# A change to a kernel

A Trainium2 kernel in Tile for eight cores. Each change is traced through the code before it is run; then its result is given, and at the end why.

## The inputs

From the reference program:

~~~python
D_MODEL = 1024
BATCH = 1
SEQ = 1024
DEPTH = 1
RET_HEADS = 4
RET_DK = 128
RET_DV = 256
RET_CHUNK = 128
GLA_HEADS = 4
GLA_DK = 128
GLA_DV = 256
GLA_RANK = 16
GLA_TAU = 16.0
GLA_LOG_GATE_MIN = -1.0
GLA_CHUNK = 64
SWA_Q_HEADS = 16
SWA_KV_HEADS = 4
SWA_HEAD_DIM = 64
SWA_WINDOW = 128
N_BRANCH = 3
BRANCH_WIDTH = RET_HEADS * RET_DV
D_FF = -(-8 * D_MODEL // (3 * 256)) * 256
NORM_EPS = 1e-6
GN_EPS = 1e-5
IN_SPLITS = (
    RET_HEADS * RET_DK, RET_HEADS * RET_DK, RET_HEADS * RET_DV, RET_HEADS * RET_DV,
    GLA_HEADS * GLA_DK, GLA_HEADS * GLA_DK, GLA_HEADS * GLA_DV, GLA_HEADS * GLA_DV, GLA_RANK,
    SWA_Q_HEADS * SWA_HEAD_DIM, SWA_KV_HEADS * SWA_HEAD_DIM, SWA_KV_HEADS * SWA_HEAD_DIM,
    N_BRANCH * D_MODEL,
)
D_IN = sum(IN_SPLITS)
kernel_name = "hybrid_retnet_gla_swa_gated_block"
_drawn_inputs = setup_float32
def setup_float32(seed: int = 0) -> dict:
    key = jax.random.key(0)
    ks = jax.random.split(key, 17)
    f32 = jnp.float32
    def nrm(k, shape, scale):
        return jax.random.normal(k, shape, f32) * scale
    def gain(k, n):
        return 1.0 + nrm(k, (DEPTH, n), 0.05)
    return {
        'x': nrm(ks[0], (BATCH, SEQ, D_MODEL), 1.0),
        'norm_mix_pre': gain(ks[1], D_MODEL),
        'norm_mix_post': gain(ks[2], D_MODEL),
        'w_in': nrm(ks[3], (DEPTH, D_MODEL, D_IN), D_MODEL ** -0.5),
        'ret_norm_w': gain(ks[4], RET_HEADS * RET_DV),
        'ret_norm_b': nrm(ks[5], (DEPTH, RET_HEADS * RET_DV), 0.02),
        'gla_w_alpha2': nrm(ks[6], (DEPTH, GLA_RANK, GLA_HEADS * GLA_DK), GLA_RANK ** -0.5),
        'gla_b_alpha': nrm(ks[7], (DEPTH, GLA_HEADS * GLA_DK), 0.1),
        'gla_norm_w': gain(ks[8], GLA_HEADS * GLA_DV),
        'attn_sinks': nrm(ks[9], (DEPTH, SWA_Q_HEADS), 0.5),
        'w_branch': nrm(ks[10], (DEPTH, N_BRANCH, BRANCH_WIDTH, D_MODEL), BRANCH_WIDTH ** -0.5),
        'w_out': nrm(ks[11], (DEPTH, D_MODEL, D_MODEL), D_MODEL ** -0.5),
        'norm_ffn_pre': gain(ks[12], D_MODEL),
        'norm_ffn_post': gain(ks[13], D_MODEL),
        'ffn_w_gate': nrm(ks[14], (DEPTH, D_MODEL, D_FF), D_MODEL ** -0.5),
        'ffn_w_up': nrm(ks[15], (DEPTH, D_MODEL, D_FF), D_MODEL ** -0.5),
        'ffn_w_down': nrm(ks[16], (DEPTH, D_FF, D_MODEL), D_FF ** -0.5),
    }
def setup_float32(seed=0):
    import zlib
    import numpy as np
    out = dict(_drawn_inputs(seed))
    spreads = {}
    factors = {'ret_norm_b': 4.897, 'attn_sinks': 3.247}
    for name, (base, spread) in spreads.items():
        noise = np.random.default_rng([zlib.crc32(name.encode()), seed]).standard_normal(out[name].shape)
        drawn = base * np.exp(spread * noise) if base else spread * noise
        out[name] = __import__('jax').numpy.asarray(drawn.astype(out[name].dtype))
    for name, factor in factors.items():
        out[name] = (out[name] * factor).astype(out[name].dtype)
    return out
def setup_inputs():
    return {k: jnp.asarray(v).astype(jnp.bfloat16) for k, v in setup_float32(0).items()}
~~~

## The kernel

This version passes the check below. Parts that the changes do not touch are left out, as marked.

~~~python
# ... lines 1 to 6 stand in the diff
U8 = mybir.dt.int8
ACT = mybir.ActivationFunctionType
ALU = mybir.AluOpType
AX = mybir.AxisListType
S = 1024
D = 1024
NT = 8
KD = 8
DFF = 2816
NF = DFF // 128
NEG = -1.0e30
GROUP = [list(range(8))]
# ... lines 19 to 24 left out
OFF = {}
def _lay(start, items):
    for name, kb in items:
        OFF[name] = int(start)
# ... lines 29 to 35 stand in the diff
_lay(OFF["wbr1"], [("za", 4), ("zm", 4), ("bcum", 4), ("junka", 2), ("junkv", 2)])
_e = _lay(Z1, [("hT", 16), ("wqk", 4), ("wvg", 8), ("wsq", 2), ("wskv", 3.25), ("wgt", 6), ("setup", 0.5)])
assert _e <= Z2
_e = _lay(Z2, [("vt", 4), ("ga_t", 4), ("gb_t", 4), ("sdec", 4), ("edec", 4), ("einv", 4),
               ("L", 8), ("P", 8), ("smask", 2), ("bias", 2), ("AT", 2), ("cmask", 0.5),
               ("sqz", 4), ("svz", 4), ("gaT", 2), ("qdT", 2), ("kiT", 2), ("skT", 2),
# ... lines 42 to 45 left out
_lay(OFF["edec"], [("msgl", 4)])
_lay(OFF["wout"], [("PT", 4)])
_lay(OFF["smask"], [("kit", 2)])
_lay(OFF["gaT"], [("y", 2)])
# ... lines 50 to 59 stand in the diff
    return {
        "ret_norm_w": (None, head),
        "ret_norm_b": (None, head),
        "gla_norm_w": (None, head),
# ... lines 64 to 67 left out
def kernel(tc, ins, outs):
    nc = tc.nc
    out = outs[0]
    pid_sp = nc.sync.partition_id()
    pid_dve = nc.vector.partition_id()
    x = ins["x"][0]
# ... lines 74 to 77 left out
    ):
        small = [SMALL0]
        seen = {}
        def kt(shape, dt, name, bufs=1):
            free = math.prod(shape[1:]) * mybir.dt.size(dt)
            off = OFF.get(name, seen.get(name))
            if off is None:
                off = seen[name] = small[0]
                small[0] += -(-free // 32) * 32 * bufs
                assert small[0] <= SMALL1, (name, small[0])
            return keep.tile(shape, dt, name=name, tag=name, bufs=bufs, offset=off)
        def bank(shape, dt=F32, name="mm", tag="mm", bufs=8):
            return psp.tile(shape, dt, name=name, tag=tag, bufs=bufs)
        wbr = [None, None, None]
        ident = kt([128, 128], BF16, "ident")
        mhalf = kt([128, 8], F32, "mhalf")
        msgg = kt([128, 8, 3, 128], BF16, "msgg")
        msgs = kt([128, 8, 128], BF16, "msgs")
# ... lines 96 to 105 stand in the diff
            tc.manual_schedule(engines={ET.PE, ET.Activation, ET.DVE, ET.Pool, ET.SP}),
            tc.collective(
                replica_groups=GROUP, shared_outs=[rcvg[:], rcvs[:], rcvl[:]], sems=3
# ... lines 109 to 120 stand in the diff
            nc.sync.dma_start(
                out=wskv[:, :, 128:192], in_=w_in[:, :, bass.ds(C_SK + 256 + kv_off, 64)]
            )
            alpha2 = kt([16, 128], BF16, "alpha2")
            nc.sync.dma_start(out=alpha2[:], in_=ins["gla_w_alpha2"][0])
            balpha = kt([128, 1], BF16, "balpha")
            nc.sync.dma_start(out=balpha[:], in_=ins["gla_b_alpha"].rearrange("o p -> p o"))
            lnw = kt([128, 3, 256], BF16, "lnw")
            for i, nm in enumerate(("ret_norm_w", "ret_norm_b", "gla_norm_w")):
                nc.sync.dma_start(out=lnw[:, i, :], in_=ins[nm][0:1, :].to_broadcast([128, 256]))
            sink = kt([128, 2], BF16, "sink")
            nc.sync.dma_start(out=sink[:], in_=ins["attn_sinks"][0:1, :].to_broadcast([128, 2]))
            wsq = kt([128, KD, 128], BF16, "wsq")
            nc.sync.dma_start(out=wsq[:], in_=w_in[:, :, bass.ds(C_SQ + pid_sp * 128, 128)])
# ... lines 135 to 147 left out
            wgt = kt([128, KD, 3, 128], BF16, "wgt")
            nc.sync.dma_start(
                out=wgt[:].rearrange("p k n c -> p k (n c)"),
                in_=w_in[:, :, bass.ds(C_GATE + pid_sp * 384, 384)],
            )
            ones_f = kt([128, 128], BF16, "setup")
            nc.gpsimd.memset(ones_f[:], 1.0)
            nc.gpsimd.memset(mhalf[:], -0.5)
            nc.gpsimd.affine_select(
# ... lines 157 to 166 stand in the diff
            svz = kt([128, 2, NT, 128], BF16, "svz")
            nc.vector.memset(svz[:], 0.0)
            hT = kt([128, KD, S], BF16, "hT")
            ssx = kt([128, NT], F32, "ssx")
# ... lines 171 to 177 stand in the diff
                    jk = kt([128, D], BF16, "junkv")
                    nc.vector.scalar_tensor_tensor(
                        out=jk[:], in0=xs, scalar=1.0, in1=xs, op0=ALU.mult, op1=ALU.mult,
                        accum_out=ssx[:, t : t + 1],
                    )
                nc.gpsimd.tensor_scalar(
                    rsx[:, t : t + 1], ssx[:, t : t + 1], 1.0 / D, 1e-6, ALU.mult, ALU.add
                )
                nc.gpsimd.tensor_tensor(
                    rsx[:, t : t + 1], rsx[:, t : t + 1], mhalf[:, 0:1], ALU.pow
# ... lines 188 to 190 left out
            def flip(half, k):
                ps = bank([128, 512], BF16)
                for j in range(4):
                    nc.tensor.transpose(
                        ps[:, j * 128 : (j + 1) * 128],
# ... lines 196 to 202 stand in the diff
            def proj(lhs_of_k, half, m=128):
                ps = bank([m, 512])
                for k in range(KD):
                    nc.tensor.matmul(
                        ps[:], lhsT=lhs_of_k(k), rhs=hT[:, k, half * 512 : (half + 1) * 512],
                        start=(k == 0), stop=(k == KD - 1),
                    )
                return slice(half * 512, (half + 1) * 512), ps
            gat = kt([128, NT, 16], BF16, "gat")
            def svga(half):
                ps = bank([128, 4, 80])
                for j in range(4):
                    t = half * 4 + j
                    for k in range(KD):
                        nc.tensor.matmul(
                            ps[:, j, :], lhsT=hT[:, k, t * 128 : (t + 1) * 128],
                            rhs=wskv[:, k, 128:208], start=(k == 0), stop=(k == KD - 1),
                        )
                ts = slice(half * 4, half * 4 + 4)
                nc.vector.tensor_copy(gat[:, ts, :], ps[:, :, 64:80])
                nc.scalar.copy(svz[:, 0, ts, 0:64], ps[:, :, 0:64])
                nc.scalar.copy(svz[:, 1, ts, 64:128], ps[:, :, 0:64])
            warm = bank([128, 512])
            for _ in range(13):
                nc.tensor.matmul(warm[:], lhsT=ident[:], rhs=svz[:, 0, 0:4, :], start=True, stop=True)
            for t in range(4):
# ... lines 229 to 267 stand in the diff
            nc.gpsimd.tensor_scalar_mul(hsel[:], cst[:, 0:2], 0.5)
            nc.gpsimd.tensor_copy(wskv[:, :, 64:128], wskv[:, :, 0:64])
            dist_i = kt([128, 256], I32, "dist_i")
# ... lines 271 to 273 left out
            bias = kt([128, 2, 256], F32, "bias")
            for a in range(2):
                nc.gpsimd.tensor_scalar_mul(bias[:, a, :], dist[:], cst[:, 4 + a : 5 + a])
            nc.gpsimd.affine_select(
                out=bias[:], in_=bias[:], pattern=[[0, 2], [-1, 256]],
# ... lines 279 to 298 left out
            AT = kt([128, NT, 128], BF16, "AT")
# ... lines 300 to 308 left out
            def sq_proj(half):
                sl, ps = proj(lambda k: wsq[:, k, :], half)
                nc.scalar.mul(sqz[0:64, 0, sl], ps[0:64, :], 0.125)
                nc.scalar.mul(sqz[64:128, 1, sl], ps[64:128, :], 0.125)
            def sk_proj(half):
                sl, ps = proj(lambda k: wskv[:, k, 0:128], half)
                nc.vector.tensor_copy(skT[:, sl], ps[:])
            sq_proj(0)
            svga(1)
            gaT = kt([16, S], BF16, "gaT")
            pst = bank([16, S], BF16)
            for t in range(NT):
                nc.tensor.transpose(pst[:, t * 128 : (t + 1) * 128], gat[:, t, :], ident[:])
            nc.vector.tensor_copy(gaT[:], pst[:])
            sq_proj(1)
            za = kt([128, S], F32, "za")
            zm = kt([128, S], F32, "zm")
            for half in range(2):
# ... lines 327 to 334 stand in the diff
            sk_proj(1)
            nc.vector.scalar_tensor_tensor(
                out=w_eff[:], in0=lnw[:, 2, :], scalar=hsel[:, 1:2], in1=w_tmp[:],
                op0=ALU.mult, op1=ALU.add,
            )
            vt = kt([128, NT, 256], BF16, "vt")
            ga_t = kt([128, NT, 256], BF16, "ga_t")
            gb_t = kt([128, NT, 256], BF16, "gb_t")
            def vg_proj(t):
                ps = bank([128, 2, 256])
                for k in range(KD):
                    nc.tensor.matmul(
                        ps[:].rearrange("p a c -> p (a c)"),
                        lhsT=hT[:, k, t * 128 : (t + 1) * 128],
                        rhs=wvg[:, k, :, :].rearrange("p a c -> p (a c)"),
                        start=(k == 0), stop=(k == KD - 1),
                    )
                return ps
            def vg_out(t, ps):
                nc.scalar.copy(vt[:, t, :], ps[:, 0, :])
                th = kt([128, 256], BF16, "th", bufs=2)
                nc.scalar.activation(th[:], ps[:, 1, :], ACT.Tanh, scale=0.5)
                gs = kt([128, 256], BF16, "gs", bufs=2)
                nc.vector.scalar_tensor_tensor(
                    out=gs[:], in0=th[:], scalar=1.0, in1=ps[:, 1, :],
                    op0=ALU.add, op1=ALU.mult,
                )
                nc.gpsimd.tensor_mul(ga_t[:, t, :], gs[:], w_eff[:])
                nc.gpsimd.tensor_mul(gb_t[:, t, :], gs[:], b_eff[:])
            class Window:
                def __init__(self, g):
                    self.g = g
                def scores(self):
# ... lines 368 to 373 left out
                    for j in range(4):
# ... lines 375 to 383 left out
                        for a in range(2):
                            i = 2 * j + a
                            nc.vector.tensor_tensor_reduce(
                                out=self.L[:, i, k0:], in0=ps[:, a, k0:], in1=bias[:, a, k0:],
                                scale=1.0, scalar=sink_f[:, a : a + 1], op0=ALU.add, op1=ALU.max,
                                accum_out=self.mx[:, i : i + 1],
# ... lines 390 to 396 left out
                def exps(self, lo, hi):
                    for i in range(lo, hi):
                        k0 = 0 if self.g * 4 + i // 2 > 0 else 128
                        nc.scalar.activation(
                            self.P[:, i, k0:], self.L[:, i, k0:], ACT.Exp,
                            bias=self.nm[:, i : i + 1], accum_out=self.sm[:, i : i + 1],
# ... lines 403 to 405 left out
                def norm(self):
                    nc.vector.tensor_add(self.sm[:], self.sm[:], self.es[:])
                    nc.vector.reciprocal(self.sm[:], self.sm[:])
                    for i in range(8):
                        k0 = 0 if self.g * 4 + i // 2 > 0 else 128
                        nc.vector.tensor_scalar_mul(
                            self.P[:, i, k0:], self.P[:, i, k0:], self.sm[:, i : i + 1]
                        )
                def flip(self):
                    g = self.g
                    self.PT = kt([128, 8, 2, 128], BF16, "PT")
                    for j2 in range(2):
                        pt = bank([128, 4, 2, 128], BF16)
                        for i2 in range(4):
                            i = j2 * 4 + i2
                            for kb in range(2):
                                if g * 4 + i // 2 > 0 or kb == 1:
                                    nc.tensor.transpose(
                                        pt[:, i2, kb, :], self.P[:, i, kb * 128 : (kb + 1) * 128],
                                        ident[:],
                                    )
                        if g == 0 and j2 == 0:
                            nc.scalar.copy(self.PT[:, 0:2, 1, :], pt[:, 0:2, 1, :])
                            nc.scalar.copy(self.PT[:, 2:4, :, :], pt[:, 2:4, :, :])
                        else:
                            nc.scalar.copy(self.PT[:, j2 * 4 : j2 * 4 + 4, :, :], pt[:])
                def values(self):
                    g = self.g
                    po = bank([128, 4, 128])
                    for j in range(4):
                        n = g * 4 + j
                        idx = [(a, kb) for a in range(2) for kb in range(2) if n > 0 or kb == 1]
                        for m, (a, kb) in enumerate(idx):
# ... lines 439 to 442 left out
                            )
                    nc.scalar.copy(msgs[:, g * 4 : (g + 1) * 4, :], po[:])
            w0, w1 = Window(0), Window(1)
# ... lines 446 to 453 stand in the diff
                out=bflat, data0=smask[:].rearrange("p n c -> p (n c)"),
                data1=zm[:], initial=0.0, op0=ALU.mult, op1=ALU.add,
            )
            mid = kt([128, NT], F32, "mid")
            nc.vector.tensor_copy(mid[:], bcum[:, :, 63])
            nc.vector.tensor_sub(
                bcum[:], bcum[:], mid[:].unsqueeze(2).to_broadcast([128, NT, 128])
# ... lines 461 to 463 left out
            w0.exps(0, 4)
            vg_out(0, v0)
            v1 = vg_proj(1)
# ... lines 467 to 484 stand in the diff
                sl, ps = proj(lambda k: wqk[:, k, 1, :], half)
                nc.vector.tensor_mul(kiT[:, sl], ps[:], einv[:, sl])
            def q_proj(half):
                sl, ps = proj(lambda k: wqk[:, k, 0, :], half)
                nc.vector.scalar_tensor_tensor(
                    out=qdT[:, sl], in0=ps[:], scalar=128.0 ** -0.5, in1=edec[:, sl],
                    op0=ALU.mult, op1=ALU.mult,
                )
            k_proj(0)
            w0.values()
            k_proj(1)
            w1.exps(0, 4)
# ... lines 497 to 503 stand in the diff
            st6 = kt([128, NT, 6], F32, "st6")
            mv = kt([128, NT, 2], F32, "mv")
            rs = kt([128, NT], F32, "rs")
            nmr = kt([128, NT], F32, "nmr")
            lin = {"st": None}
            def flip_k():
                pst = bank([128, NT, 128], BF16)
                for c in range(NT):
                    nc.tensor.transpose(pst[:, c, :], kiT[:, c * 128 : (c + 1) * 128], ident[:])
                nc.vector.tensor_copy(kit[:], pst[:])
            def intra(g):
                ps = bank([128, 4, 128])
                for j in range(4):
                    sl = slice((g * 4 + j) * 128, (g * 4 + j + 1) * 128)
                    nc.tensor.matmul(
                        ps[:, j, :], lhsT=kiT[:, sl], rhs=qdT[:, sl], start=True, stop=True
                    )
                nc.vector.copy_predicated(AT[:, g * 4 : (g + 1) * 4, :], cmask[:], ps[:])
            def state(c):
                ps = bank([128, 256])
                nc.tensor.matmul(ps[:], lhsT=kit[:, c, :], rhs=vt[:, c, :], start=True, stop=True)
                st = kt([128, 256], F32, "st", bufs=2)
                if c == 0:
                    nc.vector.tensor_copy(st[:], ps[:])
                else:
                    nc.vector.scalar_tensor_tensor(
                        out=st[:], in0=lin["st"][:], scalar=fs[:, c - 1 : c], in1=ps[:],
                        op0=ALU.mult, op1=ALU.add,
# ... lines 532 to 549 stand in the diff
                nc.vector.scalar_tensor_tensor(
                    out=m2[:], in0=mv[:, cs, 0], scalar=sel_gla, in1=mv[:, cs, 0],
                    op0=ALU.mult, op1=ALU.mult,
                )
                nc.vector.scalar_tensor_tensor(
                    out=m2[:], in0=m2[:], scalar=eps_h, in1=mv[:, cs, 1],
                    op0=ALU.add, op1=ALU.add,
                )
                nc.gpsimd.tensor_tensor(rs[:, cs], m2[:], mhalf[:, 0:2], ALU.pow)
            def head_out(g):
                cs = slice(2 * g, 2 * g + 2)
                nc.vector.scalar_tensor_tensor(
                    out=nmr[:, cs], in0=mv[:, cs, 0], scalar=nsel_ret[:], in1=rs[:, cs],
                    op0=ALU.mult, op1=ALU.mult,
                )
                lin["y", g] = []
                for j in range(2):
                    c = 2 * g + j
                    y = kt([128, 256], BF16, "y", bufs=4)
                    nc.scalar.activation(
                        y[:], lin[g][:, j, :], ACT.Identity,
                        bias=nmr[:, c : c + 1], scale=rs[:, c : c + 1],
                    )
                    nc.vector.tensor_mul(y[:], y[:], ga_t[:, c, :])
                    nc.vector.tensor_add(y[:], y[:], gb_t[:, c, :])
                    lin["y", g].append(y)
            def head_flip(g):
                tp = bank([128, 2, 2, 128], BF16)
# ... lines 578 to 583 left out
            def gates(n, half):
                _, ps = proj(lambda k: wgt[:, k, n, :], half)
                nc.scalar.activation(
                    msgg[:, half * 4 : (half + 1) * 4, n, :],
                    ps[:].rearrange("p (a c) -> p a c", a=4), ACT.Tanh, scale=0.5,
                )
            FG = [(0, 4), (4, 4), (8, 4), (12, 4), (16, 4), (20, 2)]
            wg, wu, wd = {}, {}, {}
            vg = ins["ffn_w_gate"][0].rearrange("(k p) f -> p k f", p=128)
            vu = ins["ffn_w_up"][0].rearrange("(k p) f -> p k f", p=128)
            vd = ins["ffn_w_down"][0].rearrange("(f p) d -> p f d", p=128)
            def load_ffn(i):
                f0, nf = FG[i]
                for d, v_, a in ((wg, vg, "g"), (wu, vu, "u")):
                    d[i] = kt([128, KD, nf * 128], BF16, f"w{a}{i}")
                    yield nc.sync.dma_start(out=d[i][:], in_=v_[:, :, f0 * 128 : (f0 + nf) * 128])
            def load_down(i):
                f0, nf = FG[i]
                wd[i] = kt([128, nf, D], BF16, f"wd{i}")
# ... lines 603 to 617 stand in the diff
            wout = kt([128, KD, D], BF16, "wout")
            nc.sync.dma_start(
                out=wout[:], in_=ins["w_out"][0].rearrange("(k p) d -> p k d", p=128)
# ... lines 621 to 661 stand in the diff
            gates(1, 1)
            head_flip(3)
            incl = cc.remote_dma_broadcast_einops(
                rcvl[:], msgl[:], remote_sem=cc.sems[2], rearrange="R p S b t -> S p R b t"
            )
            incg = cc.remote_dma_broadcast_einops(
                rcvg[:].rearrange("p (r n) t -> p r n t", n=3), msgg[:],
                remote_sem=cc.sems[0], rearrange="R p S n t -> S p R n t",
# ... lines 670 to 673 left out
            tc.add_manual_dep(
                late[0].ins, sent.name,
                mybir.DependencyInfo(mybir.DependencyClass.Sync, mybir.DependencyReason.DATA),
                reason="bulk loads behind the messages",
            )
# ... lines 679 to 794 stand in the diff
~~~

## The check

Each version is built for the chip and then run in the instruction-level simulator with its race detector on. The run must end, and the outputs must be finite and agree with the reference within bounds. A version can fail by a data race, a semaphore race, a deadlock, NaN or inf, wrong values, a read of memory that it has not written, or a refusal by the build. The simulator fills memory that was never written with NaN and refuses most reads of bytes that still belong to an earlier tile. Tile gives a tile its slot at its first write; tiles of one tag take their slots in the order in which the code first writes them, while other ready work may be reordered; a deadlock over slots is found when the kernel is built. The race detector takes semaphore waits and drains, with what follows from them, as order. Queue order serves between TensorE's matmuls and transposes, except in the row-tile case below; on another engine it does not order a compute instruction's write after an earlier compute instruction's read, whatever the distance. It also counts as data races, when nothing orders them, two engines on one PSUM bank and 32-partition quadrant, reads included; two matmuls from different row tiles of one tiling mode into one bank and quadrant; and two Pool instructions in which different Q7 cores both read or both write the same 16 partitions, the cores being counted from each operand's start partition. A wait on an engine's compute instruction covers its earlier compute instructions. Most reads of SBUF or PSUM bytes last written under another tensor's name are refused, padding included.

## Change 1, to the kernel above

~~~diff
--- before.py
+++ after.py
@@ -1,6 +1,7 @@
 import math
 import concourse.bass as bass
 from concourse import mybir
+from concourse.replica_groups import get_cc_xor_peer_info
 F32 = mybir.dt.float32
 BF16 = mybir.dt.bfloat16
 I32 = mybir.dt.int32
@@ -29,7 +30,7 @@
         start += kb * KB
     return int(start)
 _e = _lay(0, [("wbr0", 16), ("wbr2", 16), ("wbr1", 16), ("wout", 16), ("rcvg", 6), ("rcvs", 2),
-              ("rcvl", 4), ("fin", 2), ("xo", 2), ("wpost_b", 2), ("wpre2_b", 2), ("wpost2_b", 2),
+              ("rcvl", 4), ("fin0", 1), ("fin1", 1), ("xo", 2), ("wpost_b", 2), ("wpre2T", 0.03125), ("junk2", 1), ("wpost2_b", 2),
               ("ident", 0.25), ("mhalf", 0.03125), ("eps4", 0.03125), ("eps1", 0.03125)])
 assert _e <= Z1
 _lay(OFF["wout"], [(f"x{i}", 2) for i in range(8)])
@@ -50,10 +51,10 @@
 _lay(OFF["lnw"], [("st", 2)])
 _e = _lay(Z1, [(f"w{a}{i}", 8 if i < 5 else 4) for i in range(6) for a in "gu"])
 assert _e <= ZT
-OFF["every"] = OFF["wg0"]
+_lay(OFF["wg0"], [("every0", 7), ("every1", 7)])
 _lay(0, [(f"wd{i}", 8) for i in range(6)])
 _e = _lay(ZT, [("mT", 2), ("ms", 4), ("mm2", 4), ("yw", 4), ("x1f", 4), ("x1w", 2), ("h2T", 2),
-               ("hid", 5.5), ("sg", 2), ("dg", 0.25), ("n1", 0.0625), ("n2", 0.0625), ("n3", 0.0625)])
+               ("hid", 5.5), ("sg", 2), ("n1", 0.0625), ("n2", 0.0625), ("n3", 0.0625)])
 assert _e <= TOP, _e
 def input_shard_spec():
     head = ("core_b", "hbm")
@@ -96,10 +97,9 @@
         rcvg = kt([128, 24, 128], BF16, "rcvg")
         rcvs = kt([128, 8, 128], BF16, "rcvs")
         rcvl = kt([128, 8, 2, 128], BF16, "rcvl")
-        fin = kt([128, D], BF16, "fin")
         xo = kt([128, D], BF16, "xo")
         wpost_b = kt([128, D], BF16, "wpost_b")
-        wpre2_b = kt([128, D], BF16, "wpre2_b")
+        wpre2T = kt([128, KD], BF16, "wpre2T")
         wpost2_b = kt([128, D], BF16, "wpost2_b")
         ET = mybir.EngineType
         with (
@@ -109,12 +109,13 @@
             ) as cc,
         ):
             xt = [kt([128, D], BF16, f"x{i}") for i in range(NT)]
+            wpre = kt([128, KD], BF16, "wpre")
             for i in range(NT):
                 nc.sync.dma_start(out=xt[i][:], in_=x[i * 128 : (i + 1) * 128, :])
-            wpre = kt([128, KD], BF16, "wpre")
-            nc.sync.dma_start(
-                out=wpre[:], in_=ins["norm_mix_pre"][0].rearrange("(k p) -> p k", p=128)
-            )
+                if i == 3:
+                    nc.sync.dma_start(
+                        out=wpre[:], in_=ins["norm_mix_pre"][0].rearrange("(k p) -> p k", p=128)
+                    )
             wskv = kt([128, KD, 208], BF16, "wskv")
             kv_off = (pid_sp // 2) * 64
             nc.sync.dma_start(out=wskv[:, :, 192:208], in_=w_in[:, :, C_GA : C_GA + 16])
@@ -157,10 +158,6 @@
                 out=ident[:], in_=ones_f[:], pattern=[[-1, 128]],
                 compare_op=ALU.is_equal, fill=0.0, base=0, channel_multiplier=1,
             )
-            wpre_f = kt([128, KD], F32, "wpre_f")
-            balpha_f = kt([128, 1], F32, "balpha_f")
-            nc.gpsimd.tensor_copy(wpre_f[:], wpre[:])
-            nc.gpsimd.tensor_copy(balpha_f[:], balpha[:])
             smask = kt([128, NT, 128], BF16, "smask")
             nc.vector.memset(smask[:], 1.0)
             nc.vector.memset(smask[:, :, 0:1], 0.0)
@@ -171,7 +168,7 @@
             rsx = kt([128, NT], F32, "rsx")
             def square(t):
                 xs = xt[t][:]
-                if t in (0, 2, 4, 5, 7):
+                if t not in (1, 3):
                     jk = kt([128, D], BF16, "junka")
                     nc.scalar.activation(jk[:], xs, ACT.Square, accum_out=ssx[:, t : t + 1])
                 else:
@@ -196,7 +193,7 @@
                         xt[half * 4 + j][:, k * 128 : (k + 1) * 128], ident[:],
                     )
                 dst = hT[:, k, half * 512 : (half + 1) * 512]
-                if k in ((1, 4, 7), (1, 4, 7))[half]:
+                if k in ((6, 7), (1, 4, 7))[half]:
                     nc.scalar.activation(dst, ps[:], ACT.Copy, scale=wpre_f[:, k : k + 1])
                 else:
                     nc.vector.tensor_scalar_mul(dst, ps[:], wpre_f[:, k : k + 1])
@@ -229,39 +226,45 @@
                 square(t)
             for t in range(4):
                 scale_x(t)
+            wpre_f = kt([128, KD], F32, "wpre_f")
+            nc.vector.tensor_copy(wpre_f[:], wpre[:])
             for t in range(4, 8):
                 square(t)
-            for k in range(4):
+            for k in range(3):
                 flip(0, k)
             scale_x(4)
-            for k in range(4, 8):
+            for k in range(3, 6):
                 flip(0, k)
             for t in range(5, 8):
                 scale_x(t)
+            for k in range(6, 8):
+                flip(0, k)
             svga(0)
             for k in range(KD):
                 flip(1, k)
             sqz = kt([128, 2, S], BF16, "sqz")
             nc.gpsimd.memset(sqz[:], 0.0)
-            tab = kt([128, 6, 8], F32, "tab")
+            tab = kt([128, 7, 8], F32, "tab")
             nc.gpsimd.memset(tab[:], 0.0)
             nc.gpsimd.memset(tab[:, 0, 0:4], 1.0)
             nc.gpsimd.memset(tab[:, 1, 4:8], 1.0)
             nc.gpsimd.memset(tab[:, 3, 0:4], 1e-5)
+            nc.gpsimd.memset(tab[:, 6, 0:4], 1e30)
             nc.gpsimd.memset(tab[:, 3, 4:8], 1e-6)
             for h in range(4):
-                nc.gpsimd.memset(tab[:, 2, h : h + 1], math.log1p(-(2.0 ** (-5 - h))))
+                nc.gpsimd.memset(tab[:, 2, h : h + 1], 16.0 * math.log1p(-(2.0 ** (-5 - h))))
             for q in range(16):
                 nc.gpsimd.memset(
                     tab[:, 4 + q % 2, q // 2 : q // 2 + 1], -(2.0 ** (-8.0 * (q + 1) / 16))
                 )
-            cst = kt([128, 6], F32, "cst")
+            cst = kt([128, 7], F32, "cst")
             nc.vector.tensor_copy(
                 cst[:], tab[:, :, bass.ds(pid_dve, 1)].rearrange("p a o -> p (a o)")
             )
-            sel_ret, sel_gla, logg, eps_h = (cst[:, i : i + 1] for i in range(4))
-            selg16 = kt([128, 1], F32, "selg16")
-            nc.gpsimd.tensor_scalar_mul(selg16[:], sel_gla, 1.0 / 16.0)
+            sel_ret, sel_gla, zcap, eps_h = (cst[:, i : i + 1] for i in range(4))
+            zoff = kt([128, 1], F32, "zoff")
+            nc.gpsimd.tensor_copy(zoff[:], balpha[:])
+            nc.gpsimd.tensor_add(zoff[:], zoff[:], cst[:, 6:7])
             nsel_ret = kt([128, 1], F32, "nsel_ret")
             nc.gpsimd.tensor_scalar_mul(nsel_ret[:], sel_ret, -1.0)
             hsel = kt([128, 2], F32, "hsel")
@@ -327,8 +330,8 @@
                 ps = bank([128, 512])
                 sl = slice(half * 512, (half + 1) * 512)
                 nc.tensor.matmul(ps[:], lhsT=alpha2[:], rhs=gaT[:, sl], start=True, stop=True)
-                nc.scalar.activation(za[:, sl], ps[:], ACT.Abs, bias=balpha_f[:])
-                nc.vector.tensor_scalar(zm[:, sl], ps[:], balpha_f[:], 0.0, ALU.add, ALU.min)
+                nc.scalar.activation(za[:, sl], ps[:], ACT.Abs, bias=zoff[:])
+                nc.vector.tensor_scalar(zm[:, sl], ps[:], zoff[:], zcap, ALU.add, ALU.min)
             sk_proj(0)
             nc.scalar.activation(za[:], za[:], ACT.Exp, scale=-1.0)
             nc.scalar.activation(za[:], za[:], ACT.Ln, bias=1.0)
@@ -446,8 +449,7 @@
             w0.scores()
             v0 = vg_proj(0)
             nc.vector.tensor_sub(zm[:], zm[:], za[:])
-            nc.vector.tensor_scalar(zm[:], zm[:], selg16[:], -1.0, ALU.mult, ALU.max)
-            nc.vector.tensor_scalar_add(zm[:], zm[:], logg)
+            nc.vector.tensor_scalar(zm[:], zm[:], 1.0 / 16.0, -1.0, ALU.mult, ALU.max)
             bcum = kt([128, NT, 128], F32, "bcum")
             bflat = bcum[:].rearrange("p n c -> p (n c)")
             nc.vector.tensor_tensor_scan(
@@ -467,18 +469,19 @@
             w0.exps(4, 8)
             vg_out(1, v1)
             v2 = vg_proj(2)
+            vg_out(2, v2)
             edec = kt([128, S], F32, "edec")
             einv = kt([128, S], F32, "einv")
             nc.scalar.activation(einv[:], bflat, ACT.Exp, scale=-1.0)
             w0.norm()
-            vg_out(2, v2)
             v3 = vg_proj(3)
+            vg_out(3, v3)
+            v4 = vg_proj(4)
             nc.scalar.activation(edec[:], bflat, ACT.Exp)
             nc.scalar.activation(fs[:, 0:7], fs[:, 0:7], ACT.Exp)
             w1.scores()
-            vg_out(3, v3)
-            v4 = vg_proj(4)
             w0.flip()
+            vg_out(4, v4)
             kiT = kt([128, S], BF16, "kiT")
             qdT = kt([128, S], BF16, "qdT")
             def k_proj(half):
@@ -497,7 +500,6 @@
             q_proj(0)
             w1.exps(4, 8)
             q_proj(1)
-            w1.norm()
             kit = kt([128, NT, 128], BF16, "kit")
             sdec = kt([128, NT, 256], BF16, "sdec")
             msgl = kt([128, 8, 2, 128], BF16, "msgl")
@@ -532,18 +534,26 @@
                     )
                 lin["st"] = st
                 nc.scalar.activation(sdec[:, c + 1, :], st[:], ACT.Copy, scale=fs[:, c : c + 1])
-            def out_mm(c):
-                if c % 2 == 0:
-                    lin[c // 2] = bank([128, 2, 256])
-                ps = lin[c // 2][:, c % 2, :]
-                nc.tensor.matmul(ps, lhsT=AT[:, c, :], rhs=vt[:, c, :], start=True, stop=(c == 0))
-                if c > 0:
+            def out_mm(g):
+                lin[g] = bank([128, 2, 256])
+                for j in range(2):
+                    c = 2 * g + j
+                    ps = lin[g][:, j, :]
                     nc.tensor.matmul(
-                        ps, lhsT=qdT[:, c * 128 : (c + 1) * 128], rhs=sdec[:, c, :],
-                        start=False, stop=True,
-                    )
-                nc.vector.bn_stats(st6[:, c, :], ps)
-                nc.vector.bn_aggr(mv[:, c, :], st6[:, c, :])
+                        ps, lhsT=AT[:, c, :], rhs=vt[:, c, :], start=True, stop=(c == 0)
+                    )
+                    if c > 0:
+                        nc.tensor.matmul(
+                            ps, lhsT=qdT[:, c * 128 : (c + 1) * 128], rhs=sdec[:, c, :],
+                            start=False, stop=True,
+                        )
+                for j in range(2):
+                    c = 2 * g + j
+                    nc.vector.bn_stats(st6[:, c, :], lin[g][:, j, :])
+                for j in range(2):
+                    c = 2 * g + j
+                    nc.vector.bn_aggr(mv[:, c, :], st6[:, c, :])
+                head_stats(g)
             def head_stats(g):
                 cs = slice(2 * g, 2 * g + 2)
                 m2 = kt([128, 2], F32, "m2", bufs=2)
@@ -603,15 +613,14 @@
                 return nc.sync.dma_start(out=wd[i][:], in_=vd[:, f0 : f0 + nf, :])
             load_branch(1)
             flip_k()
+            w1.norm()
             intra(0)
-            vg_out(4, v4)
             v = vg_proj(5)
             state(0)
             w1.flip()
             vg_out(5, v)
             v = vg_proj(6)
             state(1)
-            out_mm(0)
             intra(1)
             w1.values()
             vg_out(6, v)
@@ -621,41 +630,37 @@
             )
             v = vg_proj(7)
             state(2)
-            out_mm(1)
-            head_stats(0)
+            out_mm(0)
             vg_out(7, v)
             incs = cc.remote_dma_broadcast_einops(
                 rcvs[:], msgs[:], remote_sem=cc.sems[1], rearrange="R p S t -> S p R t"
             )
             nc.sync.dma_start(out=xo[:], in_=x[bass.ds(pid_sp * 128, 128), :])
             for tl, nm in (
-                (wpost_b, "norm_mix_post"), (wpre2_b, "norm_ffn_pre"), (wpost2_b, "norm_ffn_post"),
+                (wpost_b, "norm_mix_post"), (wpost2_b, "norm_ffn_post"),
             ):
                 nc.sync.dma_start(out=tl[:], in_=ins[nm][0:1, :].to_broadcast([128, D]))
+            nc.sync.dma_start(
+                out=wpre2T[:], in_=ins["norm_ffn_pre"][0].rearrange("(k p) -> p k", p=128)
+            )
             list(load_ffn(4))
             list(load_ffn(1))
             gates(2, 0)
             state(3)
-            out_mm(2)
             head_out(0)
+            gates(2, 1)
+            out_mm(1)
             state(4)
-            gates(2, 1)
-            out_mm(3)
-            head_stats(1)
             head_flip(0)
             state(5)
-            out_mm(4)
             gates(0, 0)
+            out_mm(2)
+            head_out(1)
             state(6)
-            out_mm(5)
-            head_out(1)
-            head_stats(2)
+            gates(0, 1)
+            out_mm(3)
             head_flip(1)
-            gates(0, 1)
-            out_mm(6)
-            out_mm(7)
             head_out(2)
-            head_stats(3)
             gates(1, 0)
             head_flip(2)
             head_out(3)
@@ -679,116 +684,173 @@
             cc.wait_inc(cc.sems[1], incs, acquire=[rcvs[:]])
             cc.wait_inc(cc.sems[2], incl, acquire=[rcvl[:]])
             cc.wait_inc(cc.sems[0], incg, acquire=[rcvg[:]])
-        mT = kt([128, KD, 128], BF16, "mT")
-        ms = kt([128, KD, 128], F32, "ms")
-        for n in (2, 0, 1):
-            for half in range(2):
-                ps = bank([128, 4, 128])
-                hs = slice(half * 4, half * 4 + 4)
-                for j in range(4):
-                    db = half * 4 + j
-                    for k in range(KD):
-                        rhs = rcvs[:, k, :] if n == 2 else rcvl[:, n * 4 + k // 2, k % 2, :]
+        with tc.manual_schedule(engines={ET.PE, ET.Activation, ET.DVE, ET.Pool}):
+            mT = kt([128, KD, 128], BF16, "mT")
+            ms = kt([128, KD, 128], F32, "ms")
+            for n in (2, 0, 1):
+                for half in range(2):
+                    ps = bank([128, 4, 128])
+                    hs = slice(half * 4, half * 4 + 4)
+                    for j in range(4):
+                        db = half * 4 + j
+                        for k in range(KD):
+                            rhs = rcvs[:, k, :] if n == 2 else rcvl[:, n * 4 + k // 2, k % 2, :]
+                            nc.tensor.matmul(
+                                ps[:, j, :], lhsT=wbr[n][:, k, db * 128 : (db + 1) * 128], rhs=rhs,
+                                start=(k == 0), stop=(k == KD - 1),
+                            )
+                    gate = rcvg[:, n * 8 + half * 4 : n * 8 + half * 4 + 4, :]
+                    if n == 2:
+                        nc.vector.scalar_tensor_tensor(
+                            out=ms[:, hs, :], in0=gate, scalar=1.0, in1=ps[:],
+                            op0=ALU.add, op1=ALU.mult,
+                        )
+                    else:
+                        mm2 = kt([128, 4, 128], F32, "mm2", bufs=2)
+                        nc.vector.scalar_tensor_tensor(
+                            out=mm2[:], in0=gate, scalar=1.0, in1=ps[:], op0=ALU.add, op1=ALU.mult
+                        )
+                        dst = ms if n == 0 else mT
+                        nc.vector.tensor_add(dst[:, hs, :], ms[:, hs, :], mm2[:])
+            def rstd(halves, eps, name):
+                r = kt([128, 4], F32, name)
+                for h, src in enumerate(halves):
+                    jk = kt([128, 512], BF16, "sg", bufs=2)
+                    nc.scalar.activation(jk[:], src, ACT.Square, accum_out=r[:, h : h + 1])
+                nc.gpsimd.tensor_scalar(r[:, 2:3], r[:, 0:1], 1.0 / D, eps, ALU.mult, ALU.add)
+                nc.gpsimd.tensor_scalar(r[:, 3:4], r[:, 1:2], 1.0 / D, r[:, 2:3], ALU.mult, ALU.add)
+                nc.gpsimd.tensor_tensor(r[:, 3:4], r[:, 3:4], mhalf[:, 0:1], ALU.pow)
+                return r[:, 3:4]
+            x1 = kt([128, 2, 512], F32, "x1f")
+            r1t = kt([128, 4], F32, "n1")
+            nsum = kt([128, 16], F32, "n2")
+            for h in range(2):
+                jk = kt([128, 512], BF16, "sg", bufs=2)
+                nc.scalar.activation(
+                    jk[:], xo[:, h * 512 : (h + 1) * 512], ACT.Square, scale=D ** -0.5,
+                    accum_out=nsum[:, h : h + 1],
+                )
+            nc.gpsimd.tensor_add(nsum[:, 2:3], nsum[:, 0:1], nsum[:, 1:2])
+            yps = [bank([128, 512]) for _ in range(2)]
+            for kh in range(2):
+                for h in range(2):
+                    for k in range(kh * 4, kh * 4 + 4):
                         nc.tensor.matmul(
-                            ps[:, j, :], lhsT=wbr[n][:, k, db * 128 : (db + 1) * 128], rhs=rhs,
+                            yps[h][:], lhsT=mT[:, k, :], rhs=wout[:, k, h * 512 : (h + 1) * 512],
                             start=(k == 0), stop=(k == KD - 1),
                         )
-                gate = rcvg[:, n * 8 + half * 4 : n * 8 + half * 4 + 4, :]
-                if n == 2:
-                    nc.vector.scalar_tensor_tensor(
-                        out=ms[:, hs, :], in0=gate, scalar=1.0, in1=ps[:],
-                        op0=ALU.add, op1=ALU.mult,
-                    )
-                else:
-                    mm2 = kt([128, 4, 128], F32, "mm2", bufs=2)
-                    nc.vector.scalar_tensor_tensor(
-                        out=mm2[:], in0=gate, scalar=1.0, in1=ps[:], op0=ALU.add, op1=ALU.mult
-                    )
-                    dst = ms if n == 0 else mT
-                    nc.vector.tensor_add(dst[:, hs, :], ms[:, hs, :], mm2[:])
-        def rstd(halves, eps, name):
-            r = kt([128, 4], F32, name)
-            for h, src in enumerate(halves):
+            warm = bank([128, 512])
+            for i in range(15):
+                nc.tensor.matmul(
+                    warm[:], lhsT=mT[:, i % 8, :], rhs=wout[:, i % 8, 0:512], start=True, stop=True
+                )
+            yw = []
+            for h in range(2):
+                hs = slice(h * 512, (h + 1) * 512)
                 jk = kt([128, 512], BF16, "sg", bufs=2)
-                nc.scalar.activation(jk[:], src, ACT.Square, accum_out=r[:, h : h + 1])
-            nc.gpsimd.tensor_scalar(r[:, 2:3], r[:, 0:1], 1.0 / D, eps, ALU.mult, ALU.add)
-            nc.gpsimd.tensor_scalar(r[:, 3:4], r[:, 1:2], 1.0 / D, r[:, 2:3], ALU.mult, ALU.add)
-            nc.gpsimd.tensor_tensor(r[:, 3:4], r[:, 3:4], mhalf[:, 0:1], ALU.pow)
-            return r[:, 3:4]
-        x1 = kt([128, 2, 512], F32, "x1f")
-        x1w = kt([128, D], BF16, "x1w")
-        yps = [bank([128, 512]) for _ in range(2)]
-        for kh in range(2):
+                nc.scalar.activation(jk[:], yps[h][:], ACT.Square, accum_out=r1t[:, h : h + 1])
+                yw.append(kt([128, 512], F32, "yw", bufs=2))
+                nc.vector.tensor_mul(yw[h][:], yps[h][:], wpost_b[:, hs])
+                jk = kt([128, 512], BF16, "junk2")
+                nc.vector.scalar_tensor_tensor(
+                    out=jk[:], in0=yw[h][:], scalar=2.0 / D, in1=xo[:, hs], op0=ALU.mult,
+                    op1=ALU.mult, accum_out=nsum[:, 3 + h : 4 + h],
+                )
             for h in range(2):
-                for k in range(kh * 4, kh * 4 + 4):
+                jk = kt([128, 512], BF16, "sg", bufs=2)
+                nc.scalar.activation(
+                    jk[:], yw[h][:], ACT.Square, scale=D ** -0.5, accum_out=nsum[:, 5 + h : 6 + h]
+                )
+            nc.gpsimd.tensor_scalar(r1t[:, 2:3], r1t[:, 0:1], 1.0 / D, 4e-6, ALU.mult, ALU.add)
+            nc.gpsimd.tensor_scalar(
+                r1t[:, 3:4], r1t[:, 1:2], 1.0 / D, r1t[:, 2:3], ALU.mult, ALU.add
+            )
+            r1 = r1t[:, 3:4]
+            nc.gpsimd.tensor_tensor(r1, r1, mhalf[:, 0:1], ALU.pow)
+            nc.vector.tensor_add(nsum[:, 7:9], nsum[:, 3:7:2], nsum[:, 4:7:2])
+            nc.vector.tensor_scalar(
+                nsum[:, 9:10], nsum[:, 8:9], r1, nsum[:, 7:8], ALU.mult, ALU.add
+            )
+            nc.vector.tensor_scalar(
+                nsum[:, 10:11], nsum[:, 9:10], r1, nsum[:, 2:3], ALU.mult, ALU.add
+            )
+            nc.vector.tensor_scalar(nsum[:, 11:12], nsum[:, 10:11], 0.0, 1e-6, ALU.max, ALU.add)
+            r2 = nsum[:, 12:13]
+            nc.gpsimd.tensor_tensor(r2, nsum[:, 11:12], mhalf[:, 0:1], ALU.pow)
+            x1s = kt([128, 2, 512], BF16, "x1w")
+            for h in range(2):
+                hs = slice(h * 512, (h + 1) * 512)
+                nc.vector.scalar_tensor_tensor(
+                    out=x1[:, h, :], in0=yw[h][:], scalar=r1, in1=xo[:, hs], op0=ALU.mult, op1=ALU.add
+                )
+            nc.vector.tensor_scalar_mul(x1s[:, 0, :], x1[:, 0, :], r2)
+            nc.scalar.activation(x1s[:, 1, :], x1[:, 1, :], ACT.Copy, scale=r2)
+            h2T = kt([128, KD, 128], BF16, "h2T")
+            for h in range(2):
+                tp = bank([128, 4, 128], BF16)
+                for j in range(4):
+                    nc.tensor.transpose(tp[:, j, :], x1s[:, h, j * 128 : (j + 1) * 128], ident[:])
+                hs = slice(h * 4, h * 4 + 4)
+                nc.vector.tensor_mul(
+                    h2T[:, hs, :], tp[:], wpre2T[:, hs].unsqueeze(2).to_broadcast([128, 4, 128])
+                )
+            hid = kt([128, NF, 128], BF16, "hid")
+            for i in (4, 1, 0, 2, 3, 5):
+                f0, nf = FG[i]
+                pg = bank([128, 4, 128])
+                pu = bank([128, 4, 128])
+                for w, ps in ((wg[i], pg), (wu[i], pu)):
+                    for j in range(nf):
+                        for k in range(KD):
+                            nc.tensor.matmul(
+                                ps[:, j, :], lhsT=w[:, k, j * 128 : (j + 1) * 128],
+                                rhs=h2T[:, k, :], start=(k == 0), stop=(k == KD - 1),
+                            )
+                sg = kt([128, 512], BF16, "sg", bufs=2)
+                sgv = sg[:].rearrange("p (j t) -> p j t", j=4)
+                nc.scalar.activation(sgv[:, 0:nf, :], pg[:, 0:nf, :], ACT.Silu)
+                nc.vector.tensor_mul(hid[:, f0 : f0 + nf, :], sgv[:, 0:nf, :], pu[:, 0:nf, :])
+            fps = [bank([128, 512]) for _ in range(2)]
+            last = NF - 4
+            for f, h in [(f, h) for f in range(last) for h in range(2)] + [
+                (f, h) for h in range(2) for f in range(last, NF)
+            ]:
+                if True:
                     nc.tensor.matmul(
-                        yps[h][:], lhsT=mT[:, k, :], rhs=wout[:, k, h * 512 : (h + 1) * 512],
-                        start=(k == 0), stop=(k == KD - 1),
-                    )
-        r1 = rstd([p[:] for p in yps], 4e-6, "n1")
-        for h in range(2):
-            hs = slice(h * 512, (h + 1) * 512)
-            yw = kt([128, 512], F32, "yw", bufs=2)
-            nc.vector.tensor_mul(yw[:], yps[h][:], wpost_b[:, hs])
-            nc.vector.scalar_tensor_tensor(
-                out=x1[:, h, :], in0=yw[:], scalar=r1, in1=xo[:, hs], op0=ALU.mult, op1=ALU.add
-            )
-        r2 = rstd([x1[:, h, :] for h in range(2)], 1e-6, "n2")
-        for h in range(2):
-            hs = slice(h * 512, (h + 1) * 512)
-            nc.vector.tensor_mul(x1w[:, hs], x1[:, h, :], wpre2_b[:, hs])
-        for h in range(2):
-            hs = slice(h * 512, (h + 1) * 512)
-            nc.vector.tensor_scalar_mul(x1w[:, hs], x1w[:, hs], r2)
-        h2T = kt([128, KD, 128], BF16, "h2T")
-        for h in range(2):
-            tp = bank([128, 4, 128], BF16)
-            for j in range(4):
-                k = h * 4 + j
-                nc.tensor.transpose(tp[:, j, :], x1w[:, k * 128 : (k + 1) * 128], ident[:])
-            if h == 0:
-                nc.scalar.copy(h2T[:, 0:4, :], tp[:])
-            else:
-                nc.vector.tensor_copy(h2T[:, 4:8, :], tp[:])
-        hid = kt([128, NF, 128], BF16, "hid")
-        for i in (4, 1, 0, 2, 3, 5):
-            f0, nf = FG[i]
-            pg = bank([128, 4, 128])
-            pu = bank([128, 4, 128])
-            for w, ps in ((wg[i], pg), (wu[i], pu)):
-                for j in range(nf):
-                    for k in range(KD):
-                        nc.tensor.matmul(
-                            ps[:, j, :], lhsT=w[:, k, j * 128 : (j + 1) * 128],
-                            rhs=h2T[:, k, :], start=(k == 0), stop=(k == KD - 1),
-                        )
-            sg = kt([128, 512], BF16, "sg", bufs=2)
-            sgv = sg[:].rearrange("p (j t) -> p j t", j=4)
-            nc.scalar.activation(sgv[:, 0:nf, :], pg[:, 0:nf, :], ACT.Silu)
-            nc.vector.tensor_mul(hid[:, f0 : f0 + nf, :], sgv[:, 0:nf, :], pu[:, 0:nf, :])
-        fps = [bank([128, 512]) for _ in range(2)]
-        last = NF - 4
-        for f, h in [(f, h) for f in range(last) for h in range(2)] + [
-            (f, h) for h in range(2) for f in range(last, NF)
-        ]:
-            if True:
-                nc.tensor.matmul(
-                    fps[h][:], lhsT=hid[:, f, :], rhs=wd[f // 4][:, f % 4, h * 512 : (h + 1) * 512],
-                    start=(f == 0), stop=(f == NF - 1),
-                )
-        every = kt([128, 8, D], BF16, "every")
-        with tc.collective(replica_groups=GROUP, shared_outs=[every[:]], sems=1) as cc:
+                        fps[h][:], lhsT=hid[:, f, :], rhs=wd[f // 4][:, f % 4, h * 512 : (h + 1) * 512],
+                        start=(f == 0), stop=(f == NF - 1),
+                    )
+        fin = [kt([128, 512], BF16, f"fin{h}") for h in range(2)]
+        every = [kt([128, 7, 512], BF16, f"every{h}") for h in range(2)]
+        with tc.collective(
+            replica_groups=GROUP, shared_outs=[e[:] for e in every], sems=2
+        ) as cc:
             r3 = rstd([p[:] for p in fps], 1e-6, "n3")
             for h in range(2):
                 hs = slice(h * 512, (h + 1) * 512)
                 fw = kt([128, 512], F32, "yw", bufs=2)
                 nc.vector.tensor_mul(fw[:], fps[h][:], wpost2_b[:, hs])
                 nc.vector.scalar_tensor_tensor(
-                    out=fin[:, hs], in0=fw[:], scalar=r3, in1=x1[:, h, :],
+                    out=fin[h][:], in0=fw[:], scalar=r3, in1=x1[:, h, :],
                     op0=ALU.mult, op1=ALU.add,
                 )
-            inc = cc.remote_dma_broadcast_einops(
-                every[:], fin[:], remote_sem=cc.sems[0], repeat="R p d -> S p R d"
-            )
-            cc.wait_inc(cc.sems[0], inc, acquire=[every[:]])
-            nc.sync.dma_start(out=out[0].rearrange("(r p) d -> p r d", p=128), in_=every[:])
+            for arm in tc.SwitchCoreId([ET.Pool]):
+                rank = arm.logical % 8
+                if rank == 0:
+                    cc.wait_entry_barrier(synchronizes=[])
+                    for h in range(2):
+                        cc.wait_inc(cc.sems[h], 80, acquire=[every[h][:]])
+                else:
+                    peer = get_cc_xor_peer_info(arm.logical, rank, node_id_4=arm.node_id_4)
+                    for h in range(2):
+                        cc.remote_dma(
+                            every[h][:, rank - 1, :], fin[h][:], remote_sem=cc.sems[h],
+                            pid=peer.peer_pid, routing_id=peer.peer_routing_id,
+                            dma_engine_mask=peer.peer_dma_mask,
+                        )
+            for h in range(2):
+                hs = slice(h * 512, (h + 1) * 512)
+                nc.sync.dma_start(out=out[0][0:128, hs], in_=fin[h][:])
+                nc.sync.dma_start(
+                    out=out[0][128:1024, hs].rearrange("(r p) d -> p r d", p=128), in_=every[h][:]
+                )
~~~

### Trace

1. The hunks, in order.
 - Import of `get_cc_xor_peer_info`.
 - Layout: `fin` splits into `fin0`/`fin1`; `wpre2_b` becomes `wpre2T` plus `junk2`; `every` becomes `every0`/`every1` over `wg0`; `dg` goes.
 - `wpre` DMA moves to after `i == 3`; `wpre_f` moves to DVE; `balpha_f` goes.
 - Square and flip engine choices and flip order change.
 - `tab`/`cst` gain a seventh row; `zoff` and `zcap` replace `selg16` and `logg`.
 - `vg_out` calls and `w1.norm()` move.
 - `out_mm` takes a group and calls `head_stats`.
 - The tail enters a manual schedule with a new norm formula (`nsum`).
 - The final broadcast becomes a per-core switch with `remote_dma`, then output DMAs.

2. Space. `wpre2_b` gave 2048 bytes; `wpre2T` (32) plus `junk2` (1024) take 1056, so the first region shrinks by 992. `[128,7,512]` BF16 is 7168 bytes, exactly 7 KiB, twice: 14 KiB over `wg0` (8) and `wu0` (8). `nsum` is 16 × 4 = 64 bytes, exactly the 0.0625 KiB of `n2`. In the small area `tab` grows from 192 to 224 bytes, while `balpha_f` gives back 32 and `zoff` replaces `selg16`. All fit.

3. Is `wpre_f` read before it is written? `flip` takes it from the enclosing scope when called, and `nc.vector.tensor_copy(wpre_f[:], wpre[:])` precedes `flip(0, 0)`. The flips run k = 0–2, 3–5, 6–7, so all of half 0 exists before `svga(0)`. `scale_x(4)` to `scale_x(7)` all precede `flip(1, 0)`. The body of `scale_x` is partly omitted. Nothing is read early.

4. Gate algebra. On cores 0–3, `zoff` is 1e30 + b and `zcap` is 16·log1p(...). `za` becomes 1e30, Exp gives 0, and Ln(1) gives 0. `zm` is the cap, about −0.508 for h = 0; times 1/16 gives −0.0317, above −1. On cores 4–7 `zcap` is 0 from the memset and `zoff` is b, leaving the log-sigmoid over 16, clipped at −1. These equal the old results. Both pointer scalars are FP32, as the Trainium skill's VectorE page requires of two in one instruction. `zoff` is copied, added to `cst[:, 6:7]` and read only afterwards; Tile supplies those waits.

5. Moved `vg_out` calls: each still follows its own `vg_proj`, and v4 is now drained sooner, so fewer banks stay live. `w1.norm()` still follows `w1.exps(4, 8)` and precedes `w1.flip()`, the consumer of P. No engine waits on a later instruction of its own queue.

6. `out_mm(g)`: one bank `[128, 2, 256]` FP32 is 2 KiB. Could j = 1 with `start=True` damage j = 0? The Trainium skill's PSUM page says the first matmul clears bits over the bank, not data; group j = 0 has already finished, so its sums stand. Operands: g = 0 needs `sdec[1]`, written by state(0), and is called after state(2). g = 1 needs 2 and 3, after state(3). g = 2 needs 4 and 5, after state(5). g = 3 needs 6 and 7, after state(6). `vt[:, 7]` comes from `vg_out(7, v)`, before g = 1. Each `head_out(g)` follows `out_mm(g)`, and `y` with four slots is freed by `head_flip(0)` before `head_out(2)`. About four banks are live at most.

7. Tail norm. `nsum` 0 and 1 hold the xo squares over D, 2 their sum; 3 and 4 hold 2/D·yw·xo; 5 and 6 hold yw² over D. `3:7:2` names {3,5} and `4:7:2` names {4,6}, so column 7 is the cross term and 8 the square term. Column 10 is (c8·r1 + c7)·r1 + c2, the mean square of r1·yw + xo. All columns read are written first. ACT and DVE both read `yps[h]`; Tile serializes same-bank pairs of engines. `warm` is only written, by PE in queue order, from complete `mT` and `wout`.

8. `h2T`: after the transpose partition p of block k is feature 128k + p, matching `"(k p) -> p k"` of `wpre2T`, whose DMA is issued in the first section. The multiply has one PSUM input. The result equals the old normalised product apart from rounding.

9. The switch. `rank = arm.logical % 8`. Rank 0 waits for the barrier and then `cc.wait_inc(cc.sems[h], 80, acquire=[every[h][:]])`. Rank r sends `fin[h]` to the peer at logical xor rank. For r = 1 that is core 0; for r = 4, core 0; for r = 7, core 0. Every sender targets core 0, slot r − 1. So core 0 receives all seven slots and no other core receives any.

10. Is 80 the full count? Seven equal increments of 16 would make 112, and 80 is no multiple of 7, so the masks would have to differ in size. `peer.peer_dma_mask` is not printed, and the Trainium skill does not say what increments such a mask gives. This stays open and is not counted as a fault.

11. Who reads `every`? The loop after the switch, `nc.sync.dma_start(out=out[0][128:1024, hs]..., in_=every[h][:])`, lies outside the arms, so all eight cores run it. On core 0 the 7 × 512 columns are filled. On core 3, say, the removed broadcast `every[:], fin[:] ... "R p d -> S p R d"` used to fill that buffer, and now no printed line does: its arm only sends. Could something else write those bytes? They lie at `wg0`/`wu0`, last written there by `load_ffn(0)` under the names `wg0` and `wu0`. Could the acquire cover it? It is in rank 0's arm only, and an acquire moves no data. The read therefore meets bytes last written under another tensor's name, which the check refuses. Even unrefused, rows 128–1023 of those cores' `out` would hold weights.

12. Weighing. Layout, gate algebra, regrouped outputs and the norm formula hold. The count of 80 is only possibly wrong. The read of `every` on cores 1–7 has no writer on any schedule and is the first certain fault. The forecast is a refused read of another tile's data at the output DMA, with the reservation that the builder's treatment of shared outputs on cores that receive nothing is not shown.

Verdict before the run: it reads memory that it has not written, or goes out of bounds (chance of passing: 38 in 100).

### Result

The version read memory that it had not written, or went out of bounds.

~~~text
concourse.bass_interp.WorkerFailure: Worker process crashed during simulation: 2 (exit code 1), 4 (exit code 1), 6 (exit code 1), 7 (exit code 1), 8 (exit code 1)
Worker 2 raised RuntimeError: Attempt to read data for sbuf tensor every0_1909 (id: 189) accessed memory that's potentially conflicting with
- wg0_1145 (line 89, id: 145)
(The other workers' errors are in this exception's `raised`, and on stderr.)
~~~

## Why change 1 failed

Another version passed the same check. Against the failing version:

~~~diff
--- before.py
+++ after.py
@@ -848,9 +848,11 @@
                             pid=peer.peer_pid, routing_id=peer.peer_routing_id,
                             dma_engine_mask=peer.peer_dma_mask,
                         )
-            for h in range(2):
-                hs = slice(h * 512, (h + 1) * 512)
-                nc.sync.dma_start(out=out[0][0:128, hs], in_=fin[h][:])
-                nc.sync.dma_start(
-                    out=out[0][128:1024, hs].rearrange("(r p) d -> p r d", p=128), in_=every[h][:]
-                )
+            with tc.If(pid_sp == 0):
+                for h in range(2):
+                    hs = slice(h * 512, (h + 1) * 512)
+                    nc.sync.dma_start(out=out[0][0:128, hs], in_=fin[h][:])
+                    nc.sync.dma_start(
+                        out=out[0][128:1024, hs].rearrange("(r p) d -> p r d", p=128),
+                        in_=every[h][:],
+                    )
~~~

The message names a read of `every0` that meets bytes of `wg0`. The diff lays `every0` and `every1` over `wg0` and most of `wu0` with `_lay(OFF["wg0"], ...)`. It then replaces the broadcast `"R p d -> S p R d"`, which filled `every` on every core, with sends that all go to core 0.

The arms with `rank` 1 to 7 only push `fin[h]`, into slot `rank - 1` there. Yet the output loop after the switch runs on all cores and reads `in_=every[h][:]`. A sending core's `every0` therefore has no writer, and its bytes still belong to `wg0`.

`cc.wait_inc(cc.sems[h], 80, ...)` does not help. It only declares a count, and at the join the other arms are padded up to it. The read on a sender therefore proceeds without data instead of hanging.

The deciding rule is the check's refusal of bytes last written under another tensor's name, which the message applies. The earlier kernel used the same overlay, protected by the broadcast to all and its `acquire=[every[:]]`.

`with tc.If(pid_sp == 0):` cures it: only the core that receives the data reads it.

On a chip (not run) the senders would copy FFN weights into `out` rows 128 to 1023. Whether that harms the result depends on whose `out` counts, which is not printed.

The trace in hindsight. Step 11 decided it, resting on step 9's finding that "no other core receives any". The message confirms both the pair, `every0` over `wg0`, and the kind of refusal.

Two steps are loosely worded. In step 9 rank 0 does not stop at `cc.wait_inc`, which only declares the count. In step 4 the cited page asks two pointer scalars to share a dtype. Recounted: 2048 − 1056 = 992; 7 × 512 × 2 = 7168 bytes; 16 × 4 = 64 bytes; tab 6 × 8 × 4 = 192 to 7 × 8 × 4 = 224.

Step 10's doubt about 80 is settled for the simulator: the passing version keeps that line. Step 12's reservation about shared outputs on cores that receive nothing is settled too: the read was refused.

Step 9 took the peer arithmetic from the name `get_cc_xor_peer_info`, whose body is not printed. Step 11 named `load_ffn(0)`, whose call is in left-out lines; the message confirms `wg0`. "About four banks" in step 6 was an estimate.

To carry over. When an all-core broadcast becomes sends to one core, check every later read of the receive buffer on each core, and confirm that cores which only send do not run it.
